# A change to a kernel

A Trainium2 kernel in raw Bass. Each change is traced through the code before it is run; then its result is given, and at the end why.

## The inputs

From the reference program:

~~~python
D_MODEL = 1024
BATCH = 1
SEQ = 256
DEPTH = 2
N_MEM = 256
EPS = 1e-6
NEG_INF = -1e30
HEAD_DIM = 64
ROPE_DIM = HEAD_DIM // 4
ROPE_THETA = 500000.0
A_HEADS = 8
A_WIDTH = A_HEADS * HEAD_DIM
MOBA_BLOCK = 256
MOBA_TOPK = 3
MOBA_QCHUNK = 32
B_GROUPS = 8
B_WIDTH = B_GROUPS * HEAD_DIM
GMLP_CHUNK = 128
GLA_HEADS = 4
GLA_DK = (D_MODEL // 2) // GLA_HEADS
GLA_DV = D_MODEL // GLA_HEADS
GLA_LOWRANK = 16
GLA_TAU = 16.0
GLA_CHUNK = 64
X_HEADS = 4
X_HEAD_DIM = D_MODEL // X_HEADS
D_FF = -(-8 * D_MODEL // (3 * 256)) * 256
EV_IN = 3 * A_WIDTH + 2 * B_WIDTH
OD_IN = 2 * GLA_HEADS * GLA_DK + 2 * GLA_HEADS * GLA_DV
GRID_W = 64
CTX_LEN = 256
N_MIXERS = 3
N_HEADS = 16
N_KV_HEADS = 4
HEAD_DIM_2 = D_MODEL // N_HEADS
Q_PER_KV = N_HEADS // N_KV_HEADS
QKV_DIM = (N_HEADS + 2 * N_KV_HEADS) * HEAD_DIM_2
ATTN_SCALE = HEAD_DIM_2 ** -0.5
ROPE_THETA_2 = 10000.0
BLOCK_Q = 128
WINDOW = 128
NA_WIN_H = 8
NA_WIN_W = 16
N_GROUPS = 4
EXPERTS_PER_GROUP = 8
TOP_K_IN_GROUP = 2
def setup_inputs(seed=0):
    out = dict(first_inputs(seed))
    for name, value in second_inputs(seed + 1).items():
        if name != "x":
            out[name + "_2"] = value
    return out
def setup_inputs(seed=0):
    import zlib
    import numpy as np
    out = dict(_drawn_inputs(seed))
    spreads = {}
    factors = {'norm_mem_q': 6.74,
     'norm_mem_kv': 5.951,
     'ev_q_gain': 8.0,
     'ev_k_gain': 8.0,
     'ev_b_s': 3.166,
     'ev_ln_g': 4.764,
     'ev_ln_b': 8.0,
     'od_b_g': 8.0,
     'od_o_gain': 3.105,
     'xa_q_gain': 5.734,
     'xa_k_gain': 6.839,
     'b_ada_2': 2.804,
     'g_attn_2': 8.0,
     'sink_a_2': 8.0,
     'gq_b_2': 8.0,
     'gk_b_2': 8.0,
     'b_group_2': 21.111,
     'b_router_2': 7.339}
    for name, (base, spread) in spreads.items():
        noise = np.random.default_rng([zlib.crc32(name.encode()), seed]).standard_normal(out[name].shape)
        drawn = base * np.exp(spread * noise) if base else spread * noise
        out[name] = jnp.asarray(drawn.astype(out[name].dtype))
    for name, factor in factors.items():
        out[name] = (out[name] * factor).astype(out[name].dtype)
    return out
~~~

## The kernel

This version passes the check below. Parts that the changes do not touch are left out, as marked.

~~~python
from contextlib import ExitStack
import numpy as np
import concourse.bass as bass
from concourse import mybir
F32 = mybir.dt.float32
F32R = mybir.dt.float32r
I32 = mybir.dt.int32
U32 = mybir.dt.uint32
ALU = mybir.AluOpType
ACT = mybir.ActivationFunctionType
AX = mybir.AxisListType.X
P = 128
D = 1024
KD = D // P
NB = 512
EPS = 1e-6
MASKED = -1e30
SLOTS = 6
LAND = 4
SLOT = KD * NB
EV_HEADS, HD = 8, 64
GL_HEADS, GL_DK, GL_DV, GL_CHUNK, GL_TAU = 4, 128, 256, 64, 16.0
X_HEADS, X_HD = 4, 256
D_FF = 2816
FF_K = D_FF // P
FF_W = 256
FF_SLOTS = D_FF // FF_W
Q_HEADS, KV_HEADS = 16, 4
QKV = (Q_HEADS + 2 * KV_HEADS) * HD
N_EXP, N_GRP, EXP_H = 32, 4, 512
ROWS = 64
CAP = 512
EMPTY = 4096
MODW = 6 * D
C_IDENT, C_TRIL, C_CHUNK, C_SAME, C_BEFORE, C_ONES = (P * i for i in range(6))
C_WIN0 = 6 * P
C_WIN1 = C_WIN0 + NB
C_HALF = C_WIN1 + NB
C_IOTA = C_HALF + 2
C_GROUP = C_IOTA + N_EXP
C_ASG = C_GROUP + N_EXP
C_COS = C_ASG + 8
C_SIN = C_COS + 2 * HD
C_FREQ = C_SIN + 2 * HD
C_POW = C_FREQ + 8
C_ALL = C_POW + 20
# ... lines 47 to 77 left out
class Tally:
    def __init__(self):
        self.made, self.seen, self.latest = {}, {}, None
    def up(self, sem, by=1):
        self.made[id(sem)] = self.made.get(id(sem), 0) + by
        self.latest = (sem, self.made[id(sem)])
        return sem, by
    def last(self):
        return self.latest
    def count(self, sem):
        return self.seen.get(id(sem), 0)
    def next(self, sem, n=1):
        self.seen[id(sem)] = self.seen.get(id(sem), 0) + n
        return sem, self.seen[id(sem)]
def build_program(nc, I, out, upto="all", dbg=None):
    with ExitStack() as ctx:
        def sb(name, shape, dt=F32):
            return ctx.enter_context(nc.sbuf_tensor("sb_" + name, shape, dt))
        def sem(name):
            return ctx.enter_context(nc.semaphore(name))
        bank = [ctx.enter_context(nc.psum_tensor(f"bank{b}", [P, NB], F32)) for b in range(8)]
# ... lines 99 to 103 left out
        with ExitStack() as plain:
            *ring, hb, hT, A = (plain.enter_context(nc.sbuf_tensor("sb_" + n, shapes[n], F32)) for n in shapes)
        rounded = {"sb_" + n: ctx.enter_context(nc.sbuf_tensor(f"sb_{n}_rounded", shapes[n], F32R)) for n in shapes}
        def rnd(ap):
            return bass.AP(rounded[ap.tensor.name], ap.offset, ap.ap)
        def whole(ap):
            return rnd(ap).bitcast(F32)
# ... lines 111 to 121 left out
        DR = {"mod": nc.dram_tensor("scratch_mod", [2, 2, MODW], F32, kind="Internal").ap(),
              "tok": nc.dram_tensor("scratch_tokens", [512, D], F32, kind="Internal").ap(),
              "tab": [nc.dram_tensor(f"scratch_table{l}", [N_EXP * CAP, 1], F32, kind="Internal").ap() for l in range(2)],
              "y": [nc.dram_tensor(f"scratch_y{l}", [1024, D], F32, kind="Internal").ap() for l in range(2)]}
# ... lines 126 to 136 left out
        def loop_sems(l):
            names = ["landed%d" % q for q in range(SLOTS)] + [
                "rows0", "rows1", "stored0", "stored1", "pe_gate", "pe_up", "pe_xT", "pe_aT", "pe_y_lo", "pe_y_hi", "w_hi", "w_lo",
                "x_hi", "x_lo", "gate_low", "gate_sum", "silu", "up_low", "up_sum", "acted", "aT", "y_lo", "y_hi",
                "my_free", "picked_in", "picked_out"]
            return {n: sem(f"moe{l}_{n}") for n in names}
# ... lines 143 to 145 left out
        def dense(name, w, rows, cols, widths=None):
            first[name] = len(stream)
            kr = rows // P
            for n in range(cols // NB):
                for k0 in range(0, kr, KD):
                    k1 = min(k0 + KD, kr)
                    src = w[k0 * P:k1 * P, n * NB:(n + 1) * NB].rearrange("(k p) n -> p k n", p=P)
                    stream.append((k1 - k0, NB, src))
        def gate_up(name, w):
            first[name] = len(stream)
            v = w.rearrange("(k p) (two n) -> p k two n", p=P, two=2)
            for n in range(FF_SLOTS):
                stream.append((KD, "gu", v[:, :, :, n * FF_W:(n + 1) * FF_W]))
# ... lines 159 to 172 left out
        moe_at = {}
# ... lines 174 to 177 left out
        def since(engine, signal, n):
            if not (isinstance(n, int) and n <= 0):
                engine.wait_ge(signal, n)
        def steps_less_2(engine):
            return engine.value_load(steps_i[0:1, 0:1], min_val=N_EXP // 2 - 2, max_val=CAP // ROWS * (N_EXP // 2) - 2)
        def expert_steps(engine, v, body, first=True):
            if first:
                body(0, False)
            with engine.Fori(1, v + 1) as i:
                body(i, False)
            body(v + 1, True)
        def slot_of(n):
            return ring[n % LAND][:].rearrange("p (k n) -> p k n", k=KD)
        def high_of(n):
            return ring[LAND + n % 2][:].rearrange("p (k n) -> p k n", k=KD)
        def halves(n):
            k = stream[n][0]
            return (0, k // 2), (k // 2, k)
        STAGES = ["mod", "mix0", "xa0", "ffn0", "mix1", "xa1", "ffn1", "att0", "route0", "moe0", "att1", "route1", "moe1", "all"]
        LIM = STAGES.index(upto)
        def on(stage):
            return STAGES.index(stage) <= LIM
# ... lines 200 to 203 left out
        def view(at, *dims):
            n = int(np.prod(dims))
            v = A[:, at:at + n]
            if len(dims) == 1:
                return v
            names = "abcde"[:len(dims)]
            return v.rearrange(f"p ({' '.join(names)}) -> p {' '.join(names)}", **dict(zip(names, dims)))
# ... lines 211 to 235 left out
        G = Q_HEADS // KV_HEADS
# ... lines 237 to 240 left out
        LO_X = (view(6144, KD, 4 * P), 0)
        LO_J = (view(8192, KD, 4 * P), 0)
        def low(lo, t, k0=0, k1=KD):
            v, off = lo
            return v[:, k0:k1, (off + t) * P:(off + t + 1) * P]
# ... lines 246 to 271 left out
        def heads_T(v, h, t0, n):
            return v[0:HD, h, t0 * P:t0 * P + n]
# ... lines 274 to 309 left out
        def _(sp):
# ... lines 311 to 329 left out
            def experts(l):
                m = moe[l]
                w3 = I["w_gate_2"][l], I["w_up_2"][l], I["w_down_2"][l]
                def fetch(part, j, e):
                    q = 3 * j + part
                    src = w3[part][e:e + 1, :, :] if isinstance(e, int) else w3[part][bass.ds(e, 1), :, :]
                    src = src.rearrange("o (k p) n -> p (o k) n", p=P)
                    dst = ring[q][:].rearrange("p (k n) -> p k n", k=src.shape[1])
                    sp.dma_start(dst, src).then_inc(m[f"landed{q}"], 16)
                def pair(i, last):
                    for j in range(2):
                        e = i * 2 + j
                        of = lambda n: n if isinstance(n, int) else n % N_EXP
                        if not (last and j == 1):
                            since(sp, m["pe_gate"], e)
                            fetch(0, 1 - j, of(e + 1))
                            since(sp, m["pe_up"], e)
                            fetch(1, 1 - j, of(e + 1))
                        since(sp, m["pe_y_hi"], e - 1)
                        fetch(2, j, of(e))
                sp.wait_ge(s["w_used"], moe_at[l])
                fetch(0, 0, 0)
                fetch(1, 0, 0)
# ... lines 353 to 378 left out
        def _(pe):
            c = Tally()
            busy = {}
            def claim(b):
                if b in busy:
                    pe.wait_ge(*busy[b])
            def publish(ins, b, reader, until=None):
                ins.then_inc(*c.up(full[reader][b]))
                busy[b] = until or c.next(free[reader][b])
            pending = [0]
            def using(ins, n):
                if n > pending[0]:
                    pending[0] = n
                    ins.then_inc(*c.up(s["w_used"]))
            def products(b, n, part, xs_of, lo_of, start, stop, rows=P):
                pe.wait_ge(s["w_lo"], 2 * n + part + 1)
                k0, k1 = halves(n)[part]
                wh, wl = high_of(n), slot_of(n)
                for k in range(k0, k1):
                    trio = [(xs_of(k), wh), (xs_of(k), wl)] + ([(lo_of(k), wh)] if lo_of else [])
                    for q, (x, w) in enumerate(trio):
                        ins = pe.matmul(bank[b][0:rows, :], rnd(x), rnd(w[:, k, :]), start=start and k == k0 and q == 0,
                                        stop=stop and k == k1 - 1 and q == len(trio) - 1)
                        if k == 0 and q == 0:
                            using(ins, n)
                return ins
            def transpose_tile(src, split=False):
                for half in range(2):
                    b = (T0, T1)[half]
                    claim(b)
                    for k in range(4):
                        ins = pe.transpose(bank[b][:, k * P:(k + 1) * P],
                                           src[:, (4 * half + k) * P:(4 * half + k + 1) * P], ident)
                    if split:
                        publish(ins, b, "a", c.next(free["d"][b]))
                    else:
                        publish(ins, b, "ad"[half])
            def norm(n_tiles, split=True):
                for i in range(n_tiles):
                    pe.wait_ge(*c.next(s["h_ready"]))
                    transpose_tile(hb[:, i % 2, :], split)
            def hT_settled():
                claim(T0)
                claim(T1)
            def gemm(n0, slots, tiles, reader, lo=LO2):
                u = 0
                for i in range(slots):
                    for t in tiles:
                        b = u % 4
                        claim(b)
                        for part in range(2):
                            ins = products(b, n0 + i, part, lambda k: hT[:, k, t * P:(t + 1) * P],
                                           lambda k: low(lo, t)[:, k, :], part == 0, part == 1)
                        publish(ins, b, reader(i, t))
                        u += 1
# ... lines 434 to 441 left out
            def attention(jobs):
                n = len(jobs)
                e0 = c.count(s["e_ready"])
                for j in range(n + 2):
                    if j < n:
# ... lines 447 to 472 left out
            def group_attention(jobs):
                n = len(jobs)
                e0 = c.count(s["e_ready"])
                c.next(s["e_ready"], n)
                copied = {}
# ... lines 478 to 503 left out
            def transpose_heads(src, heads, n_b=0):
                for g in range(heads // 4):
                    b = (T0, T1)[(g + n_b) % 2]
                    claim(b)
                    for k in range(4):
                        ins = pe.transpose(bank[b][0:HD, k * P:(k + 1) * P], src(4 * g + k), ident)
                    publish(ins, b, "ad"[(g + n_b) % 2])
            def out_tiles(src, tiles):
                for b in (0, 1):
                    claim(b)
                for t in tiles:
                    transpose_tile(src[:, t, :], split=True)
            def even_mixer():
                norm(2)
                hT_settled()
                gemm(first["ev_in"], 5, [0, 1], lambda i, t: "a" if i >= 3 else copy_by(i, t))
# ... lines 520 to 538 left out
            def cross(l):
                norm(4)
                hT_settled()
                gemm(first[f"xa_q{l}"], 2, [0, 1], copy_by, LO_X)
# ... lines 543 to 552 left out
            def feed_forward(l):
                norm(2)
                hT_settled()
                n0 = first[f"ff_in{l}"]
                units = [(i, t) for i in range(FF_SLOTS) for t in range(2)]
                m0 = c.count(s["mul_ready"])
                def turn(u):
                    pe.wait_ge(*c.next(s["mul_ready"]))
                    b = T0 + u % 2
                    claim(b)
                    for k in range(2):
                        ins = pe.transpose(bank[b][:, k * P:(k + 1) * P], ff_act[:, u % 2, k * P:(k + 1) * P], ident)
                    publish(ins, b, "a", c.next(free["d"][b]))
# ... lines 566 to 591 left out
            def linear_attention():
                norm(2)
                hT_settled()
                pe.wait_ge(s["small_loaded"], 64)
# ... lines 596 to 627 left out
                n = 0
                d0 = c.count(s["gla_dve"])
                for t in range(2):
                    for h in range(GL_HEADS):
# ... lines 632 to 650 left out
                for t in range(2):
                    pe.wait_ge(*c.next(s["prep_ready"]))
                    transpose_tile(gl_p[:, t, 0:D], split=True)
                hT_settled()
                gemm(first["od_out"], 2, [0, 1], lambda i, t: "d")
# ... lines 656 to 669 left out
            def joint(l):
                norm(2)
                norm(2)
                hT_settled()
                n0 = first[f"qkv{l}"]
                if l == 0:
                    gemm(n0, 3, [0, 1, 2, 3], copy_by, LO_J)
                else:
                    gemm(n0, 2, [0, 1], copy_by, LO_J)
                    gemm(n0 + 2, 1, [0, 1, 2, 3], copy_by, LO_J)
                nb = 0
                for t in range(4):
                    pe.wait_ge(*c.next(s["prep_ready"]))
                    transpose_heads(lambda h: jq[:, t, D + h * HD:D + (h + 1) * HD], KV_HEADS, nb)
                    nb += 1
                for t in range(4 if l == 0 else 2):
                    if t < 2:
                        pe.wait_ge(*c.next(s["prep_ready"]))
                        transpose_heads(lambda h: hb[:, 0, h * HD:(h + 1) * HD], Q_HEADS)
                    else:
                        pe.wait_ge(*c.next(s["prep_ready"]))
                    transpose_heads(lambda h: jq[:, t, h * HD:(h + 1) * HD], Q_HEADS)
                    hT_settled()
                    group_attention(joint_jobs(l, t))
                pe.wait_ge(*c.next(s["prep_ready"]))
                for b in (0, 1):
                    claim(b)
                gemm(first[f"w_o{l}"], 2, [0, 1, 2, 3] if l == 0 else [0, 1], lambda i, t: "d", LO_J)
            def route(l, tiles):
                norm(2, split=False)
                if tiles == 4:
                    norm(2, split=False)
                hT_settled()
                pe.wait_ge(*c.next(s["small_l"], 64))
                for t in range(tiles):
                    claim(t)
                    for k in range(KD):
                        ins = pe.matmul(bank[t][:, 0:36], hT[:, k, t * P:(t + 1) * P], mw[:, k, :], start=k == 0, stop=k == KD - 1)
                        if t == 0 and k == 0:
                            using(ins, moe_at[l])
                    publish(ins, t, "d")
                pe.wait_ge(*c.next(s["marks_ready"]))
# ... lines 712 to 726 left out
            def experts(l):
# ... lines 728 to 733 left out
                def turn_rows(j, e, landed_rows):
                    pe.wait_ge(m[f"rows{j}"], landed_rows * 16)
                    pe.sem_inc(s["pe_passed"], 1)
                    for k in range(KD):
                        ins = pe.transpose(bank[T0 + j][:, k * ROWS:(k + 1) * ROWS], mx[0:ROWS, j, k * P:(k + 1) * P], ident[0:ROWS, 0:ROWS])
                    ins.then_inc(m["pe_xT"], 1)
                def hidden(j, e, part):
                    slot = ring[3 * j + part][:].rearrange("p (k n) -> p k n", k=KD)
                    for h in range(2):
                        pe.wait_ge(m["w_lo"], e * 4 + 2 * part + h + 1)
                        for k in range(KD // 2):
                            kk = h * (KD // 2) + k
                            for q, w in enumerate((mwh[2 * part + h][:, k, :], slot[:, kk, :])):
                                ins = pe.matmul(bank[2 * j + part][:, :], rnd(mxT[:, j, kk, :]), rnd(w), start=kk == 0 and q == 0,
                                                stop=kk == KD - 1 and q == 1)
                    ins.then_inc(m[("pe_gate", "pe_up")[part]], 1)
                def turn_act(j, e):
                    pe.wait_ge(m["acted"], e + 1)
                    pe.sem_inc(s["pe_passed"], 1)
                    for k in range(4):
                        ins = pe.transpose(bank[2 * j][:, k * ROWS:(k + 1) * ROWS], mact[0:ROWS, j, k * P:(k + 1) * P], ident[0:ROWS, 0:ROWS])
                    ins.then_inc(m["pe_aT"], 1)
                def down(j, e, landed_down):
                    pe.wait_ge(m["aT"], e + 1)
                    pe.wait_ge(m[f"landed{3 * j + 2}"], landed_down * 16)
                    w = ring[3 * j + 2][:].rearrange("p (k n) -> p k n", k=4)
                    for n, part in enumerate(("lo", "hi")):
                        since(pe, m[f"y_{part}"], e)
                        for k in range(4):
                            ins = pe.matmul(bank[S0 + n][0:ROWS, :], mactT[:, j, k, :], w[:, k, n * NB:(n + 1) * NB], start=k == 0, stop=k == 3)
                        ins.then_inc(m[f"pe_y_{part}"], 1)
# ... lines 765 to 803 left out
        def _(act):
            c = Tally()
            def take(b):
                act.wait_ge(*c.next(full["a"][b]))
            def release(ins, b):
                ins.then_inc(*c.up(free["a"][b]))
            def copy_out(b, dst, src=None):
                take(b)
                release(act.activation(dst, bank[b][:, :] if src is None else src, ACT.Copy), b)
            def lo_chunks(dst):
                copy_out(T0, dst, bank[T0][:, :].rearrange("p (k n) -> p k n", k=4))
            def flag(sem_):
                act.wait_ge(*c.last())
                act.activation(st[:, 60:61], cst[:, 0:1], ACT.Copy).then_inc(*c.up(sem_))
            def high(b, dst, n=4):
                take(b)
                act.activation(rnd(dst), bank[b][:, 0:n * P].rearrange("p (k n) -> p k n", k=n), ACT.Copy).then_inc(*c.up(s["x_hi"]))
            def turned(cols):
                for t in cols:
                    for half, b in enumerate((T0, T1)):
                        high(b, hT[:, 4 * half:4 * half + 4, t * P:(t + 1) * P])
            def split(n, used=True):
                if used and n >= 2:
                    act.wait_ge(s["w_used"], n - 1)
                act.wait_ge(landed[n % LAND], 32 * (n // LAND + 1))
                for k0, k1 in halves(n):
                    act.activation(rnd(high_of(n)[:, k0:k1, :]), slot_of(n)[:, k0:k1, :], ACT.Copy).then_inc(*c.up(s["w_hi"]))
            def ahead(n):
                if n + 1 not in moe_at.values():
                    split(n + 1)
            def norm(cols):
                c.next(s["h_ready"], len(cols))
                turned(cols)
            def attention(jobs):
                n = len(jobs)
                for j in range(n + 1):
                    if j < n:
                        exponentials(j, jobs[j], at_s[:, j % 2, :], at_e[:, j % 2, :])
                    if j >= 1 and (j - 1) % 2 == 0:
                        i = j - 1
                        k = jobs[i]["nk"] // P
                        copy_out(T0, at_eT[:, i % 2, 0:k, :], bank[T0][:, 0:k * P].rearrange("p (k n) -> p k n", k=k))
            def exponentials(j, job, scores, e):
                nk, sc = job["nk"], S0 + j % 2
                act.wait_ge(*c.next(s["nmax_ready"]))
                src = bank[sc][:, 0:nk] if job["mask"] is None else scores[:, 0:nk]
                nm = st[:, 16 + j % 4:17 + j % 4]
                act.activation(e[:, 0:nk], src, ACT.Exp, bias=nm, scale=job["scale"],
                               accum_out=st[:, 20 + j % 4:21 + j % 4]).then_inc(*c.up(s["e_ready"]))
                if job["sink"] is not None:
                    h = job["sink"]
                    act.activation(st[:, 24 + j % 4:25 + j % 4], sink1[:, h:h + 1], ACT.Exp, bias=nm).then_inc(*c.up(s["es_ready"]))
# ... lines 856 to 873 left out
            def heads_out(dst, heads, n_b=0):
                for g in range(heads // 4):
                    if (g + n_b) % 2 == 0:
                        copy_out(T0, dst(4 * g), bank[T0][0:HD, :].rearrange("p (k n) -> p k n", k=4))
# ... lines 878 to 881 left out
            act.activation(rnd(silu_s[:, :, 0:2]), silu_c, ACT.Copy).then_inc(*c.up(s["act_back"]))
            split(0)
            split(1)
            act.wait_ge(*c.next(s["act_go"]))
            act.activation(ropec[:].rearrange("p t c j -> p (t c j)"), st[:, 64:96], ACT.Sin).then_inc(*c.up(s["act_back"]))
            for n in range(2, 25):
                act.wait_ge(full["d"][(n - 2) % 4], (n - 2) // 4 + 1)
                split(n, used=False)
            def even_mixer():
                norm([0, 1])
                act.wait_ge(s["mod_stored"], 32)
                for i in range(5):
# ... lines 894 to 911 left out
            def cross(l):
                norm([2, 3])
                norm([0, 1])
                for i in range(2):
                    ahead(first[f"xa_q{l}"] + i)
# ... lines 917 to 930 left out
            def feed_forward(l):
                norm([0, 1])
                n = 2 * FF_SLOTS
                for u in range(n + 2):
# ... lines 935 to 947 left out
            def linear_attention():
                norm([0, 1])
                for i in range(6):
                    ahead(first["od_in"] + i)
# ... lines 952 to 990 left out
            def joint(l):
                if l == 1:
                    split(moe_at[0])
                norm([0, 1])
                norm([2, 3])
                if l == 0:
                    for i in range(3):
                        ahead(first["qkv0"] + i)
                        for t in (0, 2):
                            copy_out((4 * i + t) % 4, jq[:, t, i * NB:(i + 1) * NB])
                else:
                    for i in range(2):
                        ahead(first["qkv1"] + i)
                        copy_out((2 * i) % 4, jq[:, 0, i * NB:(i + 1) * NB])
                    ahead(first["qkv1"] + 2)
                    for t in (0, 2):
                        copy_out(t, jq[:, t, 2 * NB:3 * NB])
                flag(s["proj_act"])
                for t in range(4):
                    heads_out(lambda h: j_kT[0:HD, h:h + 4, t * P:(t + 1) * P], KV_HEADS, t)
                for t in range(4 if l == 0 else 2):
                    if t < 2:
                        heads_out(lambda h: j_qT[0:HD, 0, h:h + 4, :], Q_HEADS)
                    heads_out(lambda h: j_qT[0:HD, 1, h:h + 4, :], Q_HEADS)
                    group_attention(joint_jobs(l, t), t)
                act.wait_ge(*c.last())
                for t in range(4 if l == 0 else 2):
                    act.activation(rnd(hT[:, :, t * P:(t + 1) * P]), j_oT[:, t], ACT.Copy).then_inc(*c.up(s["x_hi"]))
                for i in range(2):
                    ahead(first[f"w_o{l}"] + i)
            def route(l, tiles):
                for t in range(tiles):
                    act.wait_ge(*c.next(s["h_ready"]))
                    act.dma_start(DR["tok"][t * P:(t + 1) * P, :], hb[:, t % 2, :]).then_inc(s[f"tok_stored{t % 2}"], 16)
                    lo_chunks(hT[:, 0:4, t * P:(t + 1) * P])
                for _ in range(2):
                    act.wait_ge(*c.next(s["act_go"]))
                    n = 4 * tiles if _ == 0 else tiles
                    v = st[:, (32, 48)[_]:(32, 48)[_] + n]
                    act.activation(v, v, ACT.Exp).then_inc(*c.up(s["act_back"]))
            def experts(l):
                m = moe[l]
                def high_w(j, part, landed_w, parts=(0, 1)):
                    act.wait_ge(m[f"landed{3 * j + part}"], landed_w * 16)
                    slot = ring[3 * j + part][:].rearrange("p (h k n) -> p h k n", h=2, k=KD // 2)
                    for h in parts:
                        act.activation(rnd(mwh[2 * part + h]), slot[:, h, :, :], ACT.Copy).then_inc(m["w_hi"], 1)
                def high_x(j, e):
                    act.wait_ge(m["pe_xT"], e + 1)
                    act.activation(rnd(mxT[:, j, :, 0:ROWS]), bank[T0 + j][:, :].rearrange("p (k n) -> p k n", k=KD), ACT.Copy).then_inc(m["x_hi"], 1)
                def y_lo(j, e):
                    act.wait_ge(m["pe_y_lo"], e + 1)
                    since(act, m["my_free"], e - 1)
                    act.activation(my[0:ROWS, j, 0:NB], bank[S0][0:ROWS, :], ACT.Copy).then_inc(m["y_lo"], 1)
# ... lines 1045 to 1100 left out
        def _(dve):
            c = Tally()
            def step(ins):
                ins.then_inc(*c.up(s["dve_step"]))
                dve.wait_ge(*c.last())
            def settle():
                dve.wait_ge(*c.last())
            def take(b):
                dve.wait_ge(*c.next(full["d"][b]))
            def release(ins, b):
                ins.then_inc(*c.up(free["d"][b]))
            def flag(sem_):
                step(dve.tensor_copy(st[:, 61:62], cst[:, 0:1]))
                dve.tensor_copy(st[:, 62:63], cst[:, 0:1]).then_inc(*c.up(sem_))
                settle()
            def copy_out(b, dst, src=None):
                take(b)
                release(dve.tensor_copy(dst, bank[b][:, :] if src is None else src), b)
            def hi_chunks(dst):
                copy_out(T1, dst, bank[T1][:, :].rearrange("p (k n) -> p k n", k=4))
            def filled(slot, n=1):
                dve.wait_ge(*c.next(s[f"bc{slot}"], 16 * n))
            def inv_rms(tiles):
                for i, t in enumerate(tiles):
                    step(dve.tensor_tensor_reduce(hb[:, i, :], xs[:, t, :], xs[:, t, :], 1.0, 0.0, ALU.mult, ALU.add, st[:, i:i + 1]))
                    dve.tensor_scalar(st[:, 4 + i:5 + i], st[:, i:i + 1], 1.0 / D, EPS, ALU.mult, ALU.add).then_inc(*c.up(s["ms_ready"]))
            def low_parts(b, lo_dst, hi_src, n=4):
                dve.wait_ge(*c.next(s["x_hi"]))
                release(dve.tensor_tensor(rnd(lo_dst), bank[b][:, 0:n * P].rearrange("p (k n) -> p k n", k=n), whole(hi_src), ALU.subtract), b)
            def turned(tiles, lo=LO2):
                for t in tiles:
                    for half, b in enumerate((T0, T1)):
                        low_parts(b, low(lo, t, 4 * half, 4 * half + 4), hT[:, 4 * half:4 * half + 4, t * P:(t + 1) * P])
            def split(n):
                for q, (k0, k1) in enumerate(halves(n)):
                    dve.wait_ge(s["w_hi"], 2 * n + q + 1)
                    w = slot_of(n)[:, k0:k1, :]
                    dve.tensor_tensor(rnd(w), w, whole(high_of(n)[:, k0:k1, :]), ALU.subtract).then_inc(*c.up(s["w_lo"]))
            def ahead(n):
                if n + 1 not in moe_at.values():
                    split(n + 1)
            def norm(tiles, gain, shift=None, stored=None, lo=LO2, turn=True, meanwhile=None):
                settle()
                for i, t in enumerate(tiles):
                    if stored:
                        dve.wait_ge(s[f"tok_stored{i}"], stored)
                inv_rms(tiles)
                if meanwhile:
                    meanwhile()
                filled(gain)
                if shift is not None:
                    filled(shift)
                for i, t in enumerate(tiles):
                    dve.wait_ge(*c.next(s["rstd_ready"]))
                    ins = dve.scalar_tensor_tensor(hb[:, i, :], xs[:, t, :], st[:, 8 + i:9 + i], bc[:, gain, :], ALU.mult, ALU.mult)
                    if shift is not None:
                        step(ins)
                        ins = dve.tensor_tensor(hb[:, i, :], hb[:, i, :], bc[:, shift, :], ALU.add)
                    ins.then_inc(*c.up(s["h_ready"]))
                if lo and turn:
                    turned(tiles, lo)
                elif turn:
                    for t in tiles:
                        hi_chunks(hT[:, 4:8, t * P:(t + 1) * P])
# ... lines 1165 to 1205 left out
            def inverse_sum(i, job):
                q = i % 4
                total, inv = st[:, 20 + q:21 + q], st[:, 28 + q:29 + q]
                dve.wait_ge(*c.next(s["e_ready"]))
                if job["sink"] is not None:
                    dve.wait_ge(*c.next(s["es_ready"]))
                    step(dve.tensor_tensor(total, total, st[:, 24 + q:25 + q], ALU.add))
                step(dve.reciprocal(inv, total))
                return inv
# ... lines 1215 to 1246 left out
            def heads_out(dst, heads, n_b=0):
                for g in range(heads // 4):
                    if (g + n_b) % 2 == 1:
                        copy_out(T1, dst(4 * g), bank[T1][0:HD, :].rearrange("p (k n) -> p k n", k=4))
# ... lines 1251 to 1270 left out
            def modulation():
                split(0)
                split(1)
                dve.wait_ge(s["rows_loaded"], 128)
                for l in range(2):
                    for n in range(12):
# ... lines 1277 to 1279 left out
                        if m + 2 <= 24:
                            split(m + 2)
                        take(b)
                        step(dve.tensor_tensor(v, v, bank[b][0:2, :], ALU.add))
# ... lines 1284 to 1292 left out
                    if l == 0:
                        dve.wait_ge(s["x_loaded"], 32)
                        norm([0, 1], 0, turn=False)
            def even_mixer():
                turned([0, 1])
# ... lines 1298 to 1364 left out
            def cross(l):
                norm([2, 3], 0, lo=LO_X)
                norm([0, 1], 1, lo=LO_X)
                filled(2, 2)
                for i in range(2):
# ... lines 1370 to 1386 left out
            def feed_forward(l):
                norm([0, 1], 0)
                n = 2 * FF_SLOTS
                for u in range(n + 2):
# ... lines 1391 to 1395 left out
                    if u >= 2:
                        i, t = (u - 2) // 2, (u - 2) % 2
                        hi, lo = (ff_T[:, q, 2 * i:2 * i + 2, t * P:(t + 1) * P] for q in range(2))
                        low_parts((T0, T1)[t], lo, hi, 2)
                settle()
                n0 = first[f"ff_out{l}"]
# ... lines 1402 to 1407 left out
            def linear_attention():
                norm([0, 1], 0)
                filled(1)
                filled(2)
# ... lines 1412 to 1459 left out
                            release(dve.scalar_tensor_tensor(gl_S[:, h, 2, :], gl_S[:, h, 1, :], dec[:, 1, h, 0:1], bank[T1][:, 0:GL_DV],
                                                             ALU.mult, ALU.add), T1)
                        take(S0 + n % 2)
                        dve.tensor_tensor(gl_att[:, n % 4, :], bank[S0 + n % 2][:, 0:P], cst[:, C_CHUNK:C_CHUNK + P], ALU.mult).then_inc(*c.up(s["gla_dve"]))
                    if n >= 1:
                        t, h = (n - 1) // GL_HEADS, (n - 1) % GL_HEADS
                        copy_out((n - 1) % 4, gl_o[:, t, h * GL_DV:(h + 1) * GL_DV], bank[(n - 1) % 4][:, 0:GL_DV])
                settle()
                for t in range(2):
                    o = gl_o[:, t, :]
                    group_norm(o, GL_HEADS, GL_DV, [])
                    step(dve.tensor_tensor(o, o, bc[:, 1, :], ALU.mult))
                    dve.tensor_tensor(o, o, gl_p[:, t, 2 * D:3 * D], ALU.mult).then_inc(*c.up(s["prep_ready"]))
                    settle()
                turned([0, 1])
                residual(first["od_out"], [(n, t) for n in range(2) for t in range(2)])
            def rotate(x, cos, sin, dst, tmp, heads):
                wide = lambda v: v.unsqueeze(1).to_broadcast([P, heads, HD])
                h3 = lambda v: v.rearrange("p (h d) -> p h d", d=HD)
                h4 = lambda v: v.rearrange("p (h a b i) -> p h a b i", h=heads, a=2, b=2)
                dve.tensor_tensor(h3(dst), h3(x), wide(cos), ALU.mult).then_inc(*c.up(s["dve_step"]))
                s4 = sin.rearrange("p (a b i) -> p a b i", a=2, b=2)
                for b in range(2):
                    sw = s4[:, :, b, :].unsqueeze(1).to_broadcast([P, heads, 2, 16])
                    dve.tensor_tensor(h4(tmp)[:, :, :, b, :], h4(x)[:, :, :, 1 - b, :], sw, ALU.mult).then_inc(*c.up(s["dve_step"]))
                settle()
            def joint(l):
                if l == 0:
                    dve.wait_ge(s["ctx_loaded"], 32)
                norm([0, 1], 0, 1, lo=LO_J, meanwhile=None if l == 0 else lambda: split(moe_at[0]))
                norm([2, 3], 0, 1, lo=LO_J)
                if l == 0:
                    for i in range(3):
                        ahead(first["qkv0"] + i)
                        for t in (1, 3):
                            copy_out(t, jq[:, t, i * NB:(i + 1) * NB])
                else:
                    for i in range(2):
                        ahead(first["qkv1"] + i)
                        copy_out((2 * i + 1) % 4, jq[:, 1, i * NB:(i + 1) * NB])
                    ahead(first["qkv1"] + 2)
                    for t in (1, 3):
                        copy_out(t, jq[:, t, 2 * NB:3 * NB])
                settle()
                dve.wait_ge(*c.next(s["proj_act"]))
                hbf = hb[:].rearrange("p a b -> p (a b)")
                if l == 1:
                    filled(0, 2)
                for t in range(4):
                    k = jq[:, t, D:D + KV_HEADS * HD]
                    if l == 1:
                        gk = bc[:, 0, HD:2 * HD]
                        if t < 2:
                            group_norm(jq[:, t, 0:20 * HD], 20, HD, [(0, 16, bc[:, 0, 0:HD]), (16, 4, gk)])
                        else:
                            group_norm(k, 4, HD, [(0, 4, gk)])
                    if t < 2:
# ... lines 1517 to 1538 left out
                for t in tiles:
                    dve.wait_ge(*c.next(s["x_hi"]))
                    v = low(LO_J, t)
                    dve.tensor_tensor(rnd(v), j_oT[:, t], whole(hT[:, :, t * P:(t + 1) * P]), ALU.subtract).then_inc(*c.up(s["dve_step"]))
                flag(s["prep_ready"])
# ... lines 1544 to 1547 left out
            def route(l, tiles):
                norm([0, 1], 0, 1, lo=None)
                if tiles == 4:
                    norm([2, 3], 0, 1, stored=16, lo=None)
                T = tiles
                dve.wait_ge(*c.next(s["small_l"], 64))
# ... lines 1554 to 1623 left out
                def low_w(j, e, part):
                    slot = ring[3 * j + part][:].rearrange("p (h k n) -> p h k n", h=2, k=KD // 2)
                    for h in range(2):
                        dve.wait_ge(m["w_hi"], e * 4 + 2 * part + h + 1)
                        dve.tensor_tensor(rnd(slot[:, h, :, :]), slot[:, h, :, :], whole(mwh[2 * part + h]), ALU.subtract).then_inc(m["w_lo"], 1)
                def low_x(j, e):
                    dve.wait_ge(m["x_hi"], e + 1)
                    dve.tensor_tensor(rnd(mxT[:, j, :, ROWS:P]), bank[T0 + j][:, :].rearrange("p (k n) -> p k n", k=KD),
                                      whole(mxT[:, j, :, 0:ROWS]), ALU.subtract).then_inc(m["x_lo"], 1)
                def turned_act(j, e):
                    dve.wait_ge(m["pe_aT"], e + 1)
                    dve.tensor_copy(mactT[:, j, :, :], bank[2 * j][:, 0:4 * ROWS].rearrange("p (k n) -> p k n", k=4)).then_inc(m["aT"], 1)
                def y_hi(j, e):
                    dve.wait_ge(m["pe_y_hi"], e + 1)
                    since(dve, m["my_free"], e - 1)
                    dve.tensor_copy(my[0:ROWS, j, NB:2 * NB], bank[S1][0:ROWS, :]).then_inc(m["y_hi"], 1)
# ... lines 1640 to 1698 left out
                cross(1)
            if on("ffn1"):
                feed_forward(1)
            for l in range(2):
                if on(f"att{l}"):
                    joint(l)
                if on(f"route{l}"):
                    route(l, 4 - 2 * l)
                if on(f"moe{l}"):
                    experts(l)
            settle()
            if on("all"):
                inv_rms([0, 1])
                filled(0)
                for i in range(2):
                    dve.wait_ge(*c.next(s["rstd_ready"]))
                    step(dve.scalar_tensor_tensor(hb[:, i, :], xs[:, i, :], st[:, 8 + i:9 + i], bc[:, 0, :], ALU.mult, ALU.mult))
            flag(s["fin_ready"])
        def experts(pool, c, step, l):
            m = moe[l]
            tiles = 4 - 2 * l
            pool.wait_ge(*c.next(s["idx_ready"]))
            pool.wait_ge(*c.next(s["steps_ready"]))
            for q in range(2):
                pool.wait_ge(*c.next(s[f"tok_stored{q}"], 16 * tiles // 2))
            less_2 = steps_less_2(pool)
            steps = less_2 + 2
            step(pool.memset(view(0, 2 * D), 0.0))
            def apart():
                pool.sem_inc(s["pool_passed"], 1)
            def column(kind, e):
                return idx[:, kind, e:e + 1] if isinstance(e, int) else idx[:, kind, bass.ds(e, 1)]
            def gather(j, e):
                since(pool, m["pe_xT"], e - 1)
                apart()
                pool.tensor_copy(pick[:, 0, j:j + 1], column(1, e)).then_inc(m["picked_in"], 1)
                pool.wait_ge(m["picked_in"], e + 1)
                apart()
                pool.indirect_dma_start(out=mx[0:ROWS, j, :], out_offset=None, in_=DR["tok"],
                                        in_offset=bass.IndirectOffsetOnAxis(ap=pick[:, 0, j:j + 1], axis=0),
                                        bounds_check=tiles * P - 1, oob_is_err=False).then_inc(m[f"rows{j}"], 16)
            def store(j, e):
                pool.tensor_copy(pick[:, 1, j:j + 1], column(0, e)).then_inc(m["picked_out"], 1)
                pool.wait_ge(m["picked_out"], e + 1)
                pool.wait_ge(m["y_lo"], e + 1)
                pool.wait_ge(m["y_hi"], e + 1)
                apart()
                pool.indirect_dma_start(out=DR["y"][l], out_offset=bass.IndirectOffsetOnAxis(ap=pick[:, 1, j:j + 1], axis=0),
                                        in_=my[0:ROWS, j, :], in_offset=None,
                                        bounds_check=2 * tiles * P - 1, oob_is_err=False).then_inc(m[f"stored{j}"], 16)
            def pair(i, last):
                for j in range(2):
                    if not last:
                        gather(j, i * 2 + j + 2)
                    if not isinstance(i, int):
                        pool.wait_ge(m[f"stored{j}"], i * 16)
                        pool.sem_inc(m["my_free"], 1)
                    if not (isinstance(i, int) and j == 0):
                        store(1 - j, i * 2 + j - 1)
# ... lines 1758 to 1768 left out
        def _(pool):
            c = Tally()
            def step(ins):
                ins.then_inc(*c.up(s["pool_step"]))
                pool.wait_ge(*c.last())
            def fill(slot, *rows):
                at = 0
                for row in rows:
                    n = row.shape[-1]
                    pool.dma_start(bc[:, slot, at:at + n], row.partition_broadcast(P)).then_inc(s[f"bc{slot}"], 16)
                    at += n
            def norms(n=2):
                for i in range(n):
                    pool.wait_ge(*c.next(s["ms_ready"]))
                    pool.tensor_tensor(st[:, 8 + i:9 + i], st[:, 4 + i:5 + i], cst[:, C_POW:C_POW + 1], ALU.pow).then_inc(*c.up(s["rstd_ready"]))
            def normed(n=2):
                pool.wait_ge(*c.next(s["h_ready"], n))
            def stats(*groups):
                for g in groups:
                    pool.wait_ge(*c.next(s["stat_ready"]))
                    pool.tensor_tensor(st[:, 124:124 + g], st[:, 104:104 + g], cst[:, C_POW:C_POW + g], ALU.pow).then_inc(*c.up(s["stat_rstd"]))
            def mod(l, which, k):
                return dr_mod[l, which, k * D:(k + 1) * D]
# ... lines 1792 to 1800 left out
            for l in range(2):
                pool.wait_ge(*c.next(s["mod_rows"]))
                pool.dma_start(dr_mod[l], modrow[0:2, l, :]).then_inc(s["mod_stored"], 16)
                if l == 0:
                    norms()
            pool.wait_ge(s["mod_stored"], 32)
            def cross(l):
                fill(2, I["xa_q_gain"][l], I["xa_k_gain"][l])
                norms()
                normed()
                if l == 1:
                    pool.dma_start(xs[:, 2:4, :], I["ctx_2"][0].rearrange("(t p) d -> p t d", p=P)).then_inc(s["ctx_loaded"], 16)
                norms()
                normed()
                fill(0, I["norm_ffn"][l])
                stats(X_HEADS, X_HEADS, X_HEADS, X_HEADS)
            if on("mix0"):
                fill(1, I["ev_ln_g"][0].rearrange("g d -> (g d)"), I["ev_ln_b"][0].rearrange("g d -> (g d)"))
                fill(2, I["ev_q_gain"][0], I["ev_k_gain"][0])
                pool.dma_start(ev_ws, I["ev_w_s"][0].rearrange("g i j -> i g j")).then_inc(s["small_loaded"], 16)
                with nc.allow_non_contiguous_dma(reason="spatial biases by token"):
                    pool.dma_start(st[:, 144:152], I["ev_b_s"][0].rearrange("g i -> i g")).then_inc(s["small_loaded"], 16)
                normed()
                fill(0, I["norm_mem_kv"][0])
                stats(16, 16, 8, 8)
            if on("xa0"):
                pool.wait_ge(s["ms_ready"], c.count(s["ms_ready"]) + 1)
                fill(1, I["norm_mem_q"][0])
                cross(0)
            if on("ffn0"):
                norms()
                normed()
            if on("mix1"):
                fill(0, I["norm_mix"][1])
                fill(1, I["od_o_gain"][0].rearrange("h v -> (h v)"))
                fill(2, I["od_b_g"][0])
                pool.wait_ge(s["ms_ready"], c.count(s["ms_ready"]) + 1)
                pool.dma_start(g1, I["od_w_g1"][0].rearrange("(k p) n -> p k n", p=P)).then_inc(s["small_loaded"], 16)
                pool.dma_start(g2, I["od_w_g2"][0]).then_inc(s["small_loaded"], 16)
                norms()
                normed()
                fill(0, I["norm_mem_kv"][1])
                stats(GL_HEADS, GL_HEADS)
            if on("xa1"):
                pool.wait_ge(s["ms_ready"], c.count(s["ms_ready"]) + 1)
                fill(1, I["norm_mem_q"][1])
                cross(1)
            if on("ffn1"):
                norms()
                normed()
            for l in range(2):
                if on(f"att{l}"):
                    if l == 1:
                        pool.wait_ge(s["ms_ready"], c.count(s["ms_ready"]) + 1)
                    fill(0, mod(l, 0, 1))
                    fill(1, mod(l, 0, 0))
                    if l == 0:
                        with nc.allow_non_contiguous_dma(reason="a short row"):
                            pool.dma_start(sink1, I["sink_a_2"][0].partition_broadcast(P)).then_inc(s["ctx_loaded"], 16)
                    fill(2, mod(l, 0, 2))
                    norms()
                    normed()
                    fill(0, mod(l, 1, 1))
                    fill(1, mod(l, 1, 0))
                    norms()
                    normed()
                    if l == 0:
                        fill(0, mod(l, 1, 2))
                    else:
                        fill(0, I["gq_b_2"][0], I["gk_b_2"][0])
                        stats(20, 20, 4, 4)
                if on(f"route{l}"):
                    tiles = 4 - 2 * l
                    pool.wait_ge(s["ms_ready"], c.count(s["ms_ready"]) + 1)
                    fill(0, mod(l, 0, 4))
                    fill(1, mod(l, 0, 3))
                    fill(2, mod(l, 0, 5))
                    with nc.allow_non_contiguous_dma(reason="router's narrow weights"):
                        for n0, n1, w, b in ((0, 4, "w_group_2", "b_group_2"), (4, 36, "w_router_2", "b_router_2")):
                            pool.dma_start(mw[:, :, n0:n1], I[w][l].rearrange("(k p) n -> p k n", p=P)).then_inc(s["small_l"], 16)
                            pool.dma_start(rb[:, n0:n1], I[b][l].partition_broadcast(P)).then_inc(s["small_l"], 16)
                    norms()
                    normed()
                    if tiles == 4:
                        fill(0, mod(l, 1, 4))
                        fill(1, mod(l, 1, 3))
                        norms()
                        normed()
                        fill(0, mod(l, 1, 5))
                    tab = DR["tab"][l]
                    step(pool.memset(mtab.rearrange("p q s -> p (q s)"), float(EMPTY)))
                    pool.dma_start(tab.rearrange("(p s) o -> p (s o)", p=P), mtab.rearrange("p q s -> p (q s)")).then_inc(s["tab_done"], 16)
                    pool.wait_ge(*c.next(s["tab_done"], 16))
                    pool.wait_ge(*c.next(s["dest_ready"]))
                    for q in range(2 * tiles):
                        pool.indirect_dma_start(out=tab, out_offset=bass.IndirectOffsetOnAxis(ap=mdest[:, q:q + 1], axis=0),
                                                in_=cst[:, C_ASG + q:C_ASG + q + 1], in_offset=None).then_inc(s["tab_done"], 16)
                    pool.wait_ge(*c.next(s["tab_done"], 32 * tiles))
                    rows = tab.rearrange("(e q r s) o -> r e q (s o)", e=N_EXP, q=2, r=4)
                    for r in range(4):
                        pool.dma_start(mtab[r * N_EXP:(r + 1) * N_EXP, :, :], rows[r]).then_inc(s["tab_loaded"], 16)
                if on(f"moe{l}"):
                    experts(pool, c, step, l)
            if on("all"):
                pool.wait_ge(s["ms_ready"], c.count(s["ms_ready"]) + 1)
                fill(0, I["g_final_2"])
                norms()
INPUTS = [
    "x", "mem", "positions", "norm_mix", "norm_mem_q", "norm_mem_kv", "norm_ffn", "ev_w_in", "ev_q_gain",
    "ev_k_gain", "ev_w_s", "ev_b_s", "ev_ln_g", "ev_ln_b", "ev_w_out", "od_w_in", "od_w_g1", "od_w_g2", "od_b_g",
    "od_o_gain", "od_w_out", "xa_w_q", "xa_w_kv", "xa_q_gain", "xa_k_gain", "xa_w_out", "ffn_w_gu", "ffn_w_down",
    "c_2", "ctx_2", "c_ctx_2", "w_ada_2", "b_ada_2", "g_attn_2", "w_qkv_2", "w_o_2", "sink_a_2", "gq_b_2", "gk_b_2",
    "g_ffn_2", "w_group_2", "b_group_2", "w_router_2", "b_router_2", "w_gate_2", "w_up_2", "w_down_2",
    "g_final_2",
]
def kernel(**inputs):
    from concourse import bacc
    from concourse.bass_utils import run_bass_kernel_spmd
    nc = bacc.Bacc("TRN2", target_bir_lowering=False, num_devices=1)
    arrays, aps = {}, {}
# ... lines 1921 to 1923 left out
    for key, a in arrays.items():
        aps[key[3:]] = nc.dram_tensor(key, a.shape, mybir.dt.from_np(a.dtype), kind="ExternalInput").ap()
    shape = tuple(np.shape(inputs["x"]))
    out = nc.dram_tensor("out_0", shape, F32, kind="ExternalOutput").ap()
# ... lines 1928 to 1931 left out
~~~

## The check

Each version is built for the chip and then run in the instruction-level simulator with its race detector on. The run must end, and the outputs must be finite and agree with the reference within bounds. A version can fail by a data race, a semaphore race, a deadlock, NaN or inf, wrong values, a read of memory that it has not written, or a refusal by the build. The simulator fills memory that was never written with NaN and refuses most reads of bytes that still belong to an earlier tile.

## Change 1, to the kernel above

~~~diff
--- before.py
+++ after.py
@@ -1723,7 +1723,6 @@
                 pool.wait_ge(*c.next(s[f"tok_stored{q}"], 16 * tiles // 2))
             less_2 = steps_less_2(pool)
             steps = less_2 + 2
-            step(pool.memset(view(0, 2 * D), 0.0))
             def apart():
                 pool.sem_inc(s["pool_passed"], 1)
             def column(kind, e):
@@ -1834,10 +1833,9 @@
                 fill(0, I["norm_mix"][1])
                 fill(1, I["od_o_gain"][0].rearrange("h v -> (h v)"))
                 fill(2, I["od_b_g"][0])
-                pool.wait_ge(s["ms_ready"], c.count(s["ms_ready"]) + 1)
+                norms()
                 pool.dma_start(g1, I["od_w_g1"][0].rearrange("(k p) n -> p k n", p=P)).then_inc(s["small_loaded"], 16)
                 pool.dma_start(g2, I["od_w_g2"][0]).then_inc(s["small_loaded"], 16)
-                norms()
                 normed()
                 fill(0, I["norm_mem_kv"][1])
                 stats(GL_HEADS, GL_HEADS)
@@ -1854,11 +1852,11 @@
                         pool.wait_ge(s["ms_ready"], c.count(s["ms_ready"]) + 1)
                     fill(0, mod(l, 0, 1))
                     fill(1, mod(l, 0, 0))
+                    norms()
                     if l == 0:
                         with nc.allow_non_contiguous_dma(reason="a short row"):
                             pool.dma_start(sink1, I["sink_a_2"][0].partition_broadcast(P)).then_inc(s["ctx_loaded"], 16)
                     fill(2, mod(l, 0, 2))
-                    norms()
                     normed()
                     fill(0, mod(l, 1, 1))
                     fill(1, mod(l, 1, 0))
@@ -1874,12 +1872,12 @@
                     pool.wait_ge(s["ms_ready"], c.count(s["ms_ready"]) + 1)
                     fill(0, mod(l, 0, 4))
                     fill(1, mod(l, 0, 3))
+                    norms()
                     fill(2, mod(l, 0, 5))
                     with nc.allow_non_contiguous_dma(reason="router's narrow weights"):
                         for n0, n1, w, b in ((0, 4, "w_group_2", "b_group_2"), (4, 36, "w_router_2", "b_router_2")):
                             pool.dma_start(mw[:, :, n0:n1], I[w][l].rearrange("(k p) n -> p k n", p=P)).then_inc(s["small_l"], 16)
                             pool.dma_start(rb[:, n0:n1], I[b][l].partition_broadcast(P)).then_inc(s["small_l"], 16)
-                    norms()
                     normed()
                     if tiles == 4:
                         fill(0, mod(l, 1, 4))
@@ -1890,6 +1888,7 @@
                     tab = DR["tab"][l]
                     step(pool.memset(mtab.rearrange("p q s -> p (q s)"), float(EMPTY)))
                     pool.dma_start(tab.rearrange("(p s) o -> p (s o)", p=P), mtab.rearrange("p q s -> p (q s)")).then_inc(s["tab_done"], 16)
+                    step(pool.memset(view(0, 2 * D), 0.0))
                     pool.wait_ge(*c.next(s["tab_done"], 16))
                     pool.wait_ge(*c.next(s["dest_ready"]))
                     for q in range(2 * tiles):
~~~

### Trace

1. Hunks in order.
 - Pool `experts`: `step(pool.memset(view(0, 2 * D), 0.0))` is removed; it covered A columns 0..2047 and used `pool_step`.
 - Pool mix1: `wait_ge(ms_ready, count+1)` is dropped and `norms()` moves above the `g1`/`g2` loads (`small_loaded`).
 - Pool `att{l}`: `norms()` moves above the `sink1` load (`ctx_loaded`, l = 0 only) and above `fill(2, mod(l,0,2))` (`bc2`).
 - Pool `route{l}`: `norms()` moves above `fill(2)` and the four `small_l` loads.
 - Pool `route{l}`: the memset of A columns 0..2047 is added after the table-filling DMA and before the `tab_done` wait.

2. Mix1. `norms()` does `pool.wait_ge(*c.next(s["ms_ready"]))` twice, each followed by a pow incrementing `rstd_ready`. Could the later `g1`/`g2` loads block the norm that feeds them? DVE in `linear_attention` starts with `norm([0, 1], 0)`: `inv_rms` raises `ms_ready` twice, then `filled(0)` waits on a fill issued above `norms()`. The printed `small_loaded` wait is `pe.wait_ge(s["small_loaded"], 64)`, after PE's `norm(2)`, which needs DVE's `h_ready` and not `g1`/`g2`. DVE can therefore reach `h_ready` and Pool goes on to issue the loads. The dropped wait asked for the first `ms_ready`; the first trip of `norms()` asks for the same value and the second for one more. No cycle shows.

3. Attention at l = 0. Pool order is now `fill(0)`, `fill(1)`, `norms()`, then the `sink1` DMA with `.then_inc(s["ctx_loaded"], 16)`. Which earlier wait needs that increment? DVE `joint(0)` opens with `if l == 0: dve.wait_ge(s["ctx_loaded"], 32)`, ahead of `norm([0, 1], 0, 1, lo=LO_J, ...)`. The printed increments of `ctx_loaded` are 16 from the `ctx_2` load in Pool's `cross(1)` and 16 from the `sink1` load: 16 + 16 = 32, exactly the threshold.

4. Does Pool's `norms()` find `ms_ready` already raised? Pool and DVE each keep their own tally. In ffn1 Pool calls `norms()` once, taking two, and DVE's `feed_forward(1)` calls `norm([0, 1], 0)` once, making two. In `cross` both sides do two pairs. In mix1 the extra `c.count(...) + 1` wait, now gone, did not advance the tally. So after ffn1 both stand level, and the first `c.next` at att0 asks for the first increment of `joint(0)`'s `inv_rms`. That increment is on the `dve.tensor_scalar(st[:, 4 + i:5 + i] ...)` line, which comes after the `ctx_loaded` wait in DVE's stream.

5. Run by hand. Pool: fills 0 and 1 issued, then waits for `ms_ready` = N+1. DVE: `ctx_loaded` holds 16, waits for 32. The missing 16 comes from an instruction behind Pool's wait; the missing N+1 comes from one behind DVE's wait. Both streams issue in program order, so neither moves. Could another source supply the 16? Parts of the SP and Activation streams and of `joint` are left out, but no printed line there raises `ctx_loaded`, and the two printed loads already make up the 32 that DVE waits for. In the version above the change, `sink1` was issued before `norms()`, which is what kept this open. The cycle stands.

6. Attention at l = 1. DVE has no `ctx_loaded` wait there; `fill(2)` now follows `norms()`, and the norm only needs slots 0 and 1. Nothing blocks.

7. Route. DVE's `norm([0, 1], 0, 1, lo=None)` needs fills 0 and 1, both above `norms()`. The `small_l` waits of PE and DVE stand after their norms, so the later loads are still reached.

8. Moved memset. It now runs before `dest_ready`. Does anything in route still live in columns 0..2047, such as `mtab`, `mdest`, `mw` or the routing scratch? Their placement and most of DVE `route` are left out, so this cannot be decided here. Attention's own use is earlier: `normed()` waits for `h_ready`, which DVE raises after the residual that consumes the output GEMM. In any case route 0 comes after att0, where execution has already stopped.

9. Weighing. The certain fault on every schedule is the cycle at att0 between `pool.wait_ge(ms_ready)` and `dve.wait_ge(s["ctx_loaded"], 32)`, met before any moved memset. A possible overlap of the memset is only open and lies behind it. The forecast is a deadlock.

Verdict before the run: it deadlocks (chance of passing: 3 in 100).

### Result

The version deadlocked.

~~~text
DeadlockException: Deadlock detected!
simulate(): machine quiescent with 15 timeline(s) still parked — deadlock:
  Core 0: DVE waits for PL, PL waits for DVE.
  The program has branches, so an instruction said to be still to come may never run.
  Core 0: DVE is stuck at I-12423 (EventSemaphore, just before kernel.py:1125): ctx_loaded (Sem104) is 16 and must be 
~~~

## Trying a fix

Steps 3 and 5 found it: DVE at I-12423 reads `ctx_loaded` (Sem104) as 16, and the message is cut before the threshold. DVE and PL wait for each other. The repair must issue the `sink1` load before Pool's first `norms()` at att0; `fill(2, ...)` can stay behind.

~~~diff
--- before.py
+++ after.py
@@ -1853,8 +1853,8 @@
                     fill(0, mod(l, 0, 1))
                     fill(1, mod(l, 0, 0))
-                    norms()
                     if l == 0:
                         with nc.allow_non_contiguous_dma(reason="a short row"):
                             pool.dma_start(sink1, I["sink_a_2"][0].partition_broadcast(P)).then_inc(s["ctx_loaded"], 16)
+                    norms()
                     fill(2, mod(l, 0, 2))
                     normed()
~~~

The `sink1` load again stands before the `ms_ready` waits, so `ctx_loaded` can reach 32 and DVE can start its norm; no count changes. The other moved loads have their printed waits after the norms. The remaining risk is the earlier memset of A columns 0 to 2047: routing scratch whose place is left out may lie there, which would give a race or wrong values. That fault would have been hidden by the deadlock; a pass is still likelier. Chance of passing: 73 in 100.

The patched version passed the check.

The run confirms that the deadlock is gone; on a chip the patched version was not run. The patch cures the fault and gives up one part of the change, `norms()` above the `sink1` load. "The repair must issue the `sink1` load before" is too narrow: `joint` could instead wait for `ctx_loaded` after its `norm([0, 1], ...)`, whose inputs do not need it (read from the printed lines). The kept moves passed together; none was tested alone.

## Why change 1 failed

The message shows DVE and Pool waiting for each other. Each engine meets its own waits in program order, so a load issued behind a wait cannot be what lets that wait pass. Before the change Pool issued `sink1` ahead of the norm's first wait, and that order protected these lines. The Trainium skill's page on debugging hangs gives unsatisfiable semaphore waits as a cause, so a chip would hang too (not run).

The trace in hindsight. The forecast of the trace was right, and steps 3 to 5 decided it: they hold.

Step 5 set aside left-out parts of SP, Activation and `joint`; the value 16 bears it out at the stop. Step 8 left the moved memset open because most of DVE `route` is not printed. The patched version still has that memset and passed, so no fault from it showed in the simulator. The Pool moves cleared in steps 2, 6 and 7 also stand in the patched version.

To carry over. When a wait is moved ahead of a DMA on one engine's queue, check whether the engine that satisfies the wait first waits on that DMA's semaphore, directly or through another engine, counting the threshold against the increments already issued.
